# A change to a kernel

A Trainium2 kernel in raw Bass. Each change is traced through the code before it is run; then its result is given, and at the end why.

## The inputs

From the reference program:

~~~python
D_MODEL = 2048
BATCH = 1
SEQ = 256
DEPTH = 1
CTX_LEN = 256
GRID_W = 64
MIX_WIDTH = D_MODEL
MLSTM_HEAD_DIM = 128
MLSTM_HEADS = (MIX_WIDTH // 2) // MLSTM_HEAD_DIM
MLSTM_WIDTH = MLSTM_HEADS * MLSTM_HEAD_DIM
MLSTM_CHUNK = 128
DIFF_V_DIM = 128
DIFF_QK_DIM = DIFF_V_DIM // 2
DIFF_HEADS = (MIX_WIDTH - MLSTM_WIDTH) // DIFF_V_DIM
DIFF_WIDTH = DIFF_HEADS * DIFF_V_DIM
ROPE_FREQS = DIFF_QK_DIM // 4
ROPE_BASE = 10000.0
Q_BLOCK = 128
D_FF = 5632
CONV_W = 3
N_MOD = 6
EPS = 1e-6
OFF_MQ = 0
OFF_MK = MLSTM_WIDTH
OFF_MV = 2 * MLSTM_WIDTH
OFF_MO = 3 * MLSTM_WIDTH
OFF_MG = 4 * MLSTM_WIDTH
OFF_DQ = OFF_MG + 4 * MLSTM_HEADS
OFF_DK = OFF_DQ + DIFF_HEADS * 2 * DIFF_QK_DIM
OFF_DV = OFF_DK + DIFF_HEADS * 2 * DIFF_QK_DIM
IN_COLS = OFF_DV + DIFF_WIDTH
S5_WIDTH = D_MODEL // 4
S5_GROUP = 16
S5_GROUPS = S5_WIDTH // S5_GROUP
S5_STATE = 64
LRU_WIDTH = 3 * D_MODEL // 4
LRU_HEADS = 12
LRU_HEAD_DIM = LRU_WIDTH // LRU_HEADS
CONV_WIDTH = 4
LRU_C = 8.0
MOE_GROUPS = 4
def setup_inputs(seed=0):
    out = dict(first_inputs(seed))
    for name, value in second_inputs(seed + 1).items():
        if name != "x":
            out[name + "_2"] = value
    return out
def setup_inputs(seed=0):
    import zlib
    import numpy as np
    out = dict(_drawn_inputs(seed))
    spreads = {}
    factors = {'conv_qk_b': 19.947,
     'lambda_q1': 200.0,
     'conv_ffn_b': 3.16,
     'norm_mix_w_2': 2.921,
     'b_gate_2': 5.722,
     's5_lam_re_2': 200.0,
     's5_b_re_2': 2.706,
     's5_b_im_2': 2.87,
     's5_c_re_2': 2.853,
     's5_c_im_2': 3.734,
     's5_b_glu_2': 40.933,
     'lru_b_a_2': 26.463,
     'lru_b_x_2': 6.161,
     'b_router_group_2': 39.132,
     'b_router_expert_2': 35.013,
     'norm_final_w_2': 21.508,
     'lambda_q2': 2.678,
     'norm_ffn_w_2': 8.0}
    for name, (base, spread) in spreads.items():
        noise = np.random.default_rng([zlib.crc32(name.encode()), seed]).standard_normal(out[name].shape)
        drawn = base * np.exp(spread * noise) if base else spread * noise
        out[name] = __import__('jax').numpy.asarray(drawn.astype(out[name].dtype))
    for name, factor in factors.items():
        out[name] = (out[name] * factor).astype(out[name].dtype)
    return out
~~~

## The kernel

This version passes the check below. Parts that the changes do not touch are left out, as marked.

~~~python
import math
from contextlib import ExitStack
import numpy as np
import concourse.bass as bass
from concourse import mybir
F32 = mybir.dt.float32
F32R = mybir.dt.float32r
ALU = mybir.AluOpType
ACT = mybir.ActivationFunctionType
AX = mybir.AxisListType
P = 128
D = 2048
KT = D // P
T = 256
TT = T // P
NB = 512
# ... lines 17 to 29 left out
SLOT_K = 4
# ... lines 31 to 42 left out
C_ID, C_REV, C_MF, C_MB, C_ROT, C_PAIR, C_IOTA, C_ROW = 0, 128, 256, 384, 512, 640, 642, 658
# ... lines 44 to 76 left out
MOD_FIRST = 8
# ... lines 78 to 80 left out
class Gemm:
    def __init__(self, name, blocks, slots, dmas=1, stages=("free",)):
        self.name, self.blocks, self.slots, self.dmas, self.stages = name, blocks, slots, dmas, stages
CONV = ("a1", "free", "a2", "d2")
ROWS, ROWS_ADDED = ("free", "d1", "a2", "d2"), ("free", "a1", "d1", "a2", "d2")
GEMMS = [Gemm("mod", MOD_FIRST, 4),
         Gemm("mk", 2, 4, 1, CONV), Gemm("mv", 2, 4), Gemm("dk", 2, 4), Gemm("dv", 2, 4),
         Gemm("mq", 2, 4, 1, CONV), Gemm("dq", 2, 4), Gemm("mo", 2, 4),
         Gemm("wout", 4, 4, 1, ROWS)]
FFN_PARTS = [(0, 8), (8, 8), (16, 6)]
UP = ("a1", "free", "c1", "d1", "a2", "d2", "a3", "d3")
for _i, (_f, _n) in enumerate(FFN_PARTS):
# ... lines 93 to 101 stand in the diff
GEMMS += [Gemm("moe_up03", 8, 8, 2, MOE), Gemm("moe_down03", 4, 8)]
for _i in (1, 2):
    GEMMS += [Gemm(f"moe_up{_i}", 8, 4, 2, MOE), Gemm(f"moe_down{_i}", 4, 4)]
G = {g.name: g for g in GEMMS}
# ... lines 106 to 133 left out
    _g.b0, _g.base = _block, dict(_stage)
# ... lines 135 to 139 left out
KB = 1024
TWO_PI = 6.2831845
APPLY = {"h1": 0, "mix": 8, "ffn": 12, "mix2": 16, "lru": 20, "merged": 24, "moe": 28}
class Steps:
    def __init__(self, eng, sem):
        self.eng, self.sem, self.n, self.dyn = eng, sem, 0, 0
# ... lines 146 to 149 left out
def program(nc, A):
    ctx = ExitStack()
    base = (nc.sbuf_base + 63) // 64 * 64
    def at(name, shape, off, dt=F32):
        return nc.alloc_sbuf_tensor_at(name, shape, dt, offset=base + off)
    sem_of = {}
    def sem(name):
        if name not in sem_of:
            sem_of[name] = ctx.enter_context(nc.semaphore(name))
        return sem_of[name]
    with ctx:
        RAW = at("w_raw", [P, RING, SLOT_K, NB], 0)
        WHI = at("w_hi", [P, 2, SLOT_K, NB], 32 * KB, F32R)
        WLO = at("w_lo", [P, 2, SLOT_K, NB], 48 * KB, F32R)
        A0, B0 = 64 * KB, 128 * KB
# ... lines 165 to 183 left out
        HPAIR = at("h_pair", [P, KT, 2, T], A0, F32R)
        HHI, HLO = HPAIR[:, :, 0], HPAIR[:, :, 1]
        AHI = at("act_hi", [P, KT, T], A0 + 32 * KB, F32R)
        ALO = at("act_lo", [P, KT, T], A0 + 48 * KB, F32R)
# ... lines 188 to 246 left out
        LW = at("lru_w", [P, 2, 2, LH, P], A0 + 32 * KB)
        LR = at("lru_r", [P, LH, T], A0 + 40 * KB)
# ... lines 249 to 258 stand in the diff
        YLO = at("moe_y_lo", [P, NB], A0 + 6 * KB, F32R)
        A3 = at("moe_act_pack", [P, KT, P], A0 + 8 * KB, F32R)
# ... lines 261 to 288 left out
        CST = small("consts", [P, N_CONST])
        COL = small("cols", [P, N_COLS])
        MODC = small("mod_cols", [P, 96, 2])
# ... lines 292 to 305 left out
        SCALES = small("norm_scales", [P, 6, KT])
# ... lines 307 to 313 left out
        HALF = small("half_biases", [P, 72])
        RBIAS = small("router_bias", [P, 36])
        STAT = small("row_stats", [P, 48])
# ... lines 317 to 319 left out
        PS = ctx.enter_context(nc.psum_tensor("acc", [P, 8 * NB], F32))
        block = ctx.enter_context(nc.Block())
        def col(name, i=0, n=1):
            return COL[:, COL_AT[name][0] + i:COL_AT[name][0] + i + n]
# ... lines 324 to 334 left out
        stage_sem = {s: sem("blk_" + s) for s in ("free", "a1", "c1", "d1", "a2", "d2", "a3", "d3", "mt")}
# ... lines 336 to 346 left out
        def wait_block(eng, g, i, b):
            eng.wait_ge(slot_used, mult(i, 2 * g.slots) + (main_of(g, (b + 1) * g.slots - 1) + 1 + 2))
        def wait_stage(eng, st, g, i, b):
            eng.wait_ge(stage_sem[st], mult(i, 2) + (g.base.get(st, 0) + b + 1 + (2 if st == "free" else 0)))
        def all_free(eng, g):
            wait_stage(eng, "free", g, 0, g.blocks - 1)
        def to_hi(act, g, i, c):
# ... lines 354 to 361 left out
        def to_lo(dve, g, i, c):
# ... lines 363 to 382 left out
        def mod_sums_out(dve, w):
# ... lines 384 to 386 left out
            dve.tensor_tensor(MODC[:, 4 * MOD_FIRST + c0:4 * MOD_FIRST + c0 + n, 0], PS[:, at_:at_ + n],
                              col("b_mod", 4 * MOD_FIRST + c0, n), ALU.add).then_inc(sem("mod_rest"), 1)
# ... lines 389 to 406 left out
        def feed(eng, conv, g, stages, steps=None, per=0, beside=None, pre=2, last=None, begin=None, unroll=False, first=0):
            n, s = g.blocks, g.slots
            def work(i, b, prev):
                todo = list(stages)
                for q in range(s):
                    if b > 0 or q >= ahead(g):
                        conv(eng, g, i, b * s + q)
                    if beside and (n <= 4 or unroll or b == n - 1):
                        beside(b * s + q)
                    if begin and prev is None:
                        begin(q)
                    if q >= 1 and prev is not None and todo:
                        todo.pop(0)(g, i, prev)
                while prev is not None and todo:
                    todo.pop(0)(g, i, prev)
            if not first:
                work(0, 0, None)
            if n <= 4 or unroll:
                for b in range(max(first, 1), n):
                    work(0, b, b - 1)
            else:
                n0 = steps.n if steps else 0
                with eng.Fori(0, (n - 2) // 2) as i:
                    if steps:
                        steps.dyn = i * (2 * per)
                    work(i, 1, 0)
                    work(i, 2, 1)
                if steps:
                    assert steps.n == n0 + 2 * per, (g.name, steps.n - n0)
                    steps.dyn, steps.n = 0, n0 + per * (n - 2)
                work(0, n - 1, n - 2)
            if g.next:
                for c in range(min(ahead(g.next), pre)):
                    conv(eng, g.next, 0, c)
            for f in stages[:last]:
                f(g, 0, n - 1)
        def last_stages(c, g, stages):
            if c == 2:
                for f in stages[2:]:
                    f(g, 0, g.blocks - 1)
        def narrow(b, half=0):
            par = b % 2 + half
            return PS[:, par * 1024:par * 1024 + 1024].rearrange("p (j t) -> p j t", j=4)
        def wide(b):
            par = b % 2
# ... lines 452 to 458 stand in the diff
        def pair(g, b):
            par = (b + int(g.name[2])) % 2
            return PS[:, par * 2048:par * 2048 + 2048].rearrange("p (j v t) -> p j v t", j=4, v=2)
        def rows_of(g, b):
# ... lines 463 to 465 left out
            if g.name != "out2":
                return halves_of(g.b0 + b, TT)
# ... lines 468 to 486 left out
        hhi_ready, hlo_ready = sem("hhi_ready"), sem("hlo_ready")
        x_new = sem("x_new")
        @block.sync
        def _(sp):
# ... lines 491 to 539 left out
            def load(g, i, b, q, f):
# ... lines 541 to 545 left out
                for at0, n, w, row, c0 in f(mult(i, 2) + b, q):
# ... lines 547 to 554 left out
                    else:
                        sp.dma_start(RAW[:, r, :, at0:at0 + n],
                                     v[:, row, :, bass.ds(c0, n)]).then_inc(ring_in[r], 16)
# ... lines 558 to 587 left out
        def _(pool):
            pool.dma_start(COL[:], A["cols"]).then_inc(sem("cols_in"), 16)
            pool.dma_start(CST[:], A["consts"][:, 0:N_CONST]).then_inc(sem("tables_in"), 16)
            pool.dma_start(LAMV[:], A["lamv"].rearrange("p (k n) -> p k n", k=4)).then_inc(sem("tables_in"), 16)
            pool.dma_start(BG[:], A["b_gateT"]).then_inc(sem("tables_in"), 16)
            pool.dma_start(RBIAS[:], A["b_router"]).then_inc(sem("tables_in"), 16)
            pool.dma_start(WG[:], A["w_gates"].rearrange("p (k n) -> p k n", k=KT)).then_inc(sem("wg_in"), 16)
# ... lines 595 to 600 stand in the diff
            pool.dma_start(XF[:], A["xT"].rearrange("p (k t) -> p k t", k=KT)).then_inc(sem("x2_in"), 16)
            for n in range(2 * S5_TILES):
# ... lines 603 to 618 left out
            for s in range(ST_TILES):
# ... lines 620 to 630 left out
                pool.tensor_tensor(o[:, 0], o[:, 0], SM3[:, 1], ALU.subtract)
                pool.tensor_tensor(o[:, 1], o[:, 1], SM3[:, 0], ALU.add).then_inc(sem("s5_s"), 1)
                pool.wait_ge(sem("s5_s"), s + 1)
                if a == 3 and kt < 2:
                    table_in(kt + 2)
# ... lines 636 to 643 stand in the diff
        @block.scalar
        def _(act):
# ... lines 646 to 652 left out
            def out_scaled(ch):
                for k in range(4 * ch, 4 * ch + 4):
                    last = act.activation(OUTB[:, k], X[:, k], ACT.Identity, scale=col("norm_final", k))
# ... lines 656 to 658 left out
            act.wait_ge(sem("cols_in"), 16)
# ... lines 660 to 669 left out
                   .then_inc(stage_sem["free"], 1)
            def first_norm(m):
# ... lines 672 to 677 left out
                if m == SQ_SLOT + KT + 2:
# ... lines 679 to 681 left out
                    act.activation(WGH, WG[:], ACT.Copy).then_inc(sem("start_act"), 1)
            def h1_values(ch):
# ... lines 684 to 686 left out
                if ch >= 2:
                    act.wait_ge(hlo_ready, ch - 1)
                for j in range(4):
                    k = 4 * (ch // 2) + j
                    last = act.activation(TMPW[:, s, j], XIN[:, s, k, :], ACT.Identity,
                                          scale=SCALES[:, s, k:k + 1], bias=MODC[:, k, s:s + 1])
                last.then_inc(sem("h1_values"), 1)
            def h1_high(ch):
                k4 = slice(4 * (ch // 2), 4 * (ch // 2) + 4)
                act.wait_ge(sem("h1_values"), ch + 1)
                act.activation(H1HI[:, ch % 2, k4], TMPW[:, ch % 2], ACT.Copy).then_inc(hhi_ready, 1)
            def h1_direct(ch):
                act.wait_ge(sem("h1_scales"), ch // 2 + 1)
                act.wait_ge(sem("x_normed"), ch + 1)
                for k in range(4 * (ch // 2), 4 * (ch // 2) + 4):
                    last = act.activation(H1HI[:, ch % 2, k], XIN[:, ch % 2, k, :], ACT.Identity,
                                          scale=SCALES[:, ch % 2, k:k + 1], bias=MODC[:, k, ch % 2:ch % 2 + 1])
                last.then_inc(hhi_ready, 1)
# ... lines 705 to 728 left out
            def conv_in(dst, wide_, col0):
                def s1(g, i, b):
                    wait_block(act, g, i, b)
                    ps = (wide if wide_ else narrow)(g.b0 + b)
                    for j in range(4):
                        t = 4 * b + j
                        out = dst[:, t].rearrange("p s t -> p (s t)") if wide_ else dst[:, t]
                        last = act.activation(out, ps[:, j], ACT.Identity,
                                              bias=col("conv_qk_b", col0 + t), scale=col("conv_qk_w", 16 + col0 + t))
                    last.then_inc(stage_sem["a1"], 1)
# ... lines 739 to 745 left out
            def copy_out(dst, wide_, func=ACT.Copy, scale=1.0):
                def s1(g, i, b):
                    wait_block(act, g, i, b)
                    ps = (wide if wide_ else narrow)(g.b0 + b)
                    act.activation(dst(b), ps, func, scale=scale)\
                       .then_inc(stage_sem["free"], 1)
# ... lines 752 to 858 left out
                def s1(g, i, b):
                    ready(g, i, b)
                    if row == 0 and b == 0 and n == 0:
                        act.wait_ge(sem("xt_sq"), 4)
                    if row == 0 and b:
                        wait_stage(act, "a2", g, i, b - 1)
                    if row:
                        wait_stage(act, "a1" if n else "free", g, i, b)
                    for u in range(TT):
                        y = halves_of(g.b0 + b, TT)[:, u] if row == 0 and n == 0 else YT[:, b, u]
                        last = act.activation(JA[:, u], y, ACT.Square,
                                              accum_out=STAT[:, row + 4 * u + b:row + 4 * u + b + 1])
                    last.then_inc(stage_sem[st_], 1)
# ... lines 872 to 881 left out
                    squares(ps[:, 0], 0, 0).then_inc(stage_sem["free"], 1)
# ... lines 883 to 905 left out
            def turned_hi(n, scale, shift=None):
                for ch in range(4):
# ... lines 908 to 910 left out
                    for k in range(4):
# ... lines 912 to 914 left out
                        else:
                            last = act.activation(TMP[:, ch % 2, k], turned(ch)[:, k], ACT.Identity, scale=scale(kt),
                                                  bias=shift(kt))
# ... lines 918 to 922 left out
            feed(act, to_hi, G["wout"], [sum_squares(0, lambda g, i, b: wait_stage(act, "d1", g, i, b), "free", 0),
                                         sum_squares(0, lambda g, i, b: wait_stage(act, "d1", g, i, b), "a2", 8)],
                 beside=row_squares, pre=1, last=0)
# ... lines 926 to 928 left out
            def up_stages(part):
# ... lines 930 to 932 left out
                    act.activation(UR[:, b % 2], pair(g, b)[:, :, 1], ACT.Copy).then_inc(stage_sem["a1"], 1)
                def s1(g, i, b):
                    wait_stage(act, "free", g, i, b)
                    par = b % 2
                    for j in range(4):
                        t = (j // 2) * FT + j % 2 + 2 * (f0 + b)
                        w = COL_AT["conv_ffn_w"][0] + 2 * FT + t + mult(i, 4)
                        bb = COL_AT["conv_ffn_b"][0] + t + mult(i, 4)
                        last = act.activation(UC[:, par, j], UR[:, par, j], ACT.Identity,
                                              bias=COL[:, bass.ds(bb, 1)], scale=COL[:, bass.ds(w, 1)])
                    last.then_inc(stage_sem["c1"], 1)
# ... lines 944 to 970 left out
            for part in range(3):
# ... lines 972 to 980 left out
                                           .then_inc(stage_sem["free"], 1))]
                sums = [sum_squares(1, lambda g, i, b: wait_stage(act, "free", g, i, b), "a1", 0),
                        sum_squares(1, lambda g, i, b: wait_stage(act, "d1", g, i, b), "a2", 8)]
                feed(act, to_hi, G[f"down{part}"], (copy_y, [], sums)[part],
                     beside=lambda c: (last_stages(c, G[f"up{part}"], stages), s5_steps(c) if part == 0 else None),
# ... lines 986 to 991 left out
                act.activation(U5[:], narrow(g.b0 + b), ACT.Copy).then_inc(stage_sem["free"], 1)
            def x_out(g, i, b):
                wait_block(act, g, i, b)
                ps = narrow(g.b0 + b)
                for j in range(4):
                    t = 4 * b + j
                    last = act.activation(XC[:, t], ps[:, j], ACT.Identity, bias=col("lru_conv_b", t),
                                          scale=col("lru_conv_w", 36 + t))
                last.then_inc(stage_sem["a1"], 1)
            def y_out1(g, i, b):
# ... lines 1002 to 1004 left out
                act.activation(YSQ[:], narrow(g.b0 + b), ACT.Square).then_inc(sem("y_squared"), 1)
                act.wait_ge(sem("y_squared"), b + 1)
                act.activation(YSQ[:], YSQ[:], ACT.Identity, scale=0.044715, bias=1.0).then_inc(stage_sem["a1"], 1)
            def y_out2(g, i, b):
                wait_stage(act, "d1", g, i, b)
                act.activation(YSQ[:], YSQ[:], ACT.Tanh, scale=GELU_C).then_inc(stage_sem["a2"], 1)
# ... lines 1011 to 1013 left out
            def lru_in(n):
                if n:
                    act.wait_ge(sem("lru_out"), n)
# ... lines 1017 to 1026 left out
            def lru_exp(n):
                act.wait_ge(sem("lru_y"), n + 1)
                act.activation(LA[:], LR[:], ACT.Tanh)
                act.activation(LT[:], LR[:], ACT.Exp, scale=-2.0).then_inc(sem("lru_th"), 1)
                act.wait_ge(sem("lru_th"), n + 1)
                act.activation(LR[:], LR[:], ACT.Exp, scale=-1.0).then_inc(sem("lru_a"), 1)
# ... lines 1033 to 1035 left out
            def beside_gates(c):
# ... lines 1037 to 1039 left out
                if c == 1:
                    act.wait_ge(sem("s5_yt"), 1)
                    act.activation(Y5B[:], Y5B[:], ACT.Tanh, scale=GELU_C).then_inc(sem("s5_yth"), 1)
                if c == 3:
                    act.wait_ge(sem("s5_g"), 1)
                    act.wait_ge(sem("s5_s"), ST_TILES)
                    act.activation(GHI[:], Y5, ACT.Copy).then_inc(sem("s5_ghi"), 1)
# ... lines 1047 to 1052 left out
            def glu_out(g, i, b):
                wait_block(act, g, i, b)
                act.wait_ge(sem("start_dve"), 3)
                for j in range(4):
                    last = act.activation(Y5B[:, j], narrow(g.b0 + b)[:, j], ACT.Tanh, scale=0.5,
                                          bias=HALF[:, 32 + j:33 + j])
# ... lines 1059 to 1073 stand in the diff
                    act.wait_ge(sem("s5_out"), 1)
                    k4 = slice(4 * ((c + 1) % 4), 4 * ((c + 1) % 4) + 4)
                    act.activation(AHI[:, k4], OUT5[:, 4 * c:4 * c + 4], ACT.Copy).then_inc(hhi_ready, 1)
            feed(act, to_hi, G["gates0"], gate_out(0), beside=beside_gates)
            lru_root(2)
# ... lines 1079 to 1092 stand in the diff
                   .then_inc(sem("x_turned"), 1)
            def x_squares(b):
                if b:
# ... lines 1096 to 1104 left out
            def x_hi(b):
                act.wait_ge(sem("x_turned"), 2 * b + 2)
                for k in range(4 * b, 4 * b + 4):
# ... lines 1108 to 1113 stand in the diff
                if c % 4 == 1 and c > 8:
                    x_hi(c // 4 - 2)
            feed(act, to_hi, G["out2"], [], beside=beside_out2, pre=0)
# ... lines 1117 to 1126 left out
            def packed_hi(ch):
                act.wait_ge(sem("pack_values"), ch + 1)
                act.activation(PK3[:, 8 * ch:8 * ch + 8, 0:PACK], PKT[:, ch], ACT.Copy).then_inc(sem("sorted_hi"), 1)
# ... lines 1130 to 1136 left out
            def tanh_03(g, i, b):
                act.wait_ge(slot_used, mult(i, 2 * g.slots) + (main_of(g, (b + 1) * g.slots - 2) + 1 + 2))
# ... lines 1139 to 1141 left out
                act.activation(S3[:], pack_bank(b), ACT.Copy).then_inc(stage_sem["a2"], 1)
            def act_hi_03(g, i, b):
                wait_stage(act, "mt", g, i, b)
                act.activation(AHI[:, bass.ds(mult(i, 4) + 2 * b, 2)], bank(5).rearrange("p (j t) -> p j t", j=2), ACT.Copy)
                act.activation(TH3[:], bank(7, P), ACT.Tanh, scale=0.5).then_inc(stage_sem["a3"], 1)
            def y_hi_03(g, i, b):
# ... lines 1148 to 1150 left out
                act.activation(YHI[:], pack_bank(b), ACT.Copy).then_inc(sem("y_hi"), 1)
# ... lines 1152 to 1159 left out
            def y_hi(r):
                def s1(g, i, b):
                    wait_block(act, g, i, b)
                    act.wait_ge(sem("y_used"), 4 * r + b)
                    act.activation(YHI[:], halves_of(g.b0 + b, 1)[:, 0], ACT.Copy).then_inc(sem("y_hi"), 1)
# ... lines 1165 to 1198 left out
        def _(dve):
# ... lines 1200 to 1208 left out
            def split(b_hi, hi, lo, src):
                for ch in range(4):
                    sl = slice(4 * ch, 4 * ch + 4)
# ... lines 1212 to 1223 left out
                last.then_inc(stage_sem["d2"], 1)
# ... lines 1225 to 1232 left out
                    dve.sem_inc(stage_sem["free"], 1)
                    dve.sem_inc(stage_sem["a1"], 1)
# ... lines 1235 to 1244 left out
            def rows_out(n, g, scale=None):
# ... lines 1246 to 1253 left out
                wait_stage(dve, "d2", g, 0, 3)
# ... lines 1255 to 1273 left out
                for ch in range(4):
# ... lines 1275 to 1277 left out
                    dve.wait_ge(hhi_ready, at_ + ch + 1)
                    if scale is None:
                        sl = slice(4 * ch, 4 * ch + 4)
# ... lines 1281 to 1286 left out
                    last.then_inc(hlo_ready, 1)
            dve.memset(ONES[:], 1.0).then_inc(sem("ones"), 1)
            dve.wait_ge(sem("cols_in"), 16)
# ... lines 1290 to 1300 left out
            st(dve.tensor_tensor(c4[:, :, :, 1], C4F[:, 2:4], c4[:, :, :, 0].bitcast(F32), ALU.subtract))
            dve.tensor_copy(C4W[:].rearrange("p k (r v) -> p k r v", v=4),
                            C4[:].bitcast(F32).unsqueeze(2).broadcast_to([P, KT, P // 4, 4])).then_inc(sem("c_ready"), 1)
            dve.wait_ge(sem("tables_in"), 64)
            st(dve.tensor_tensor(LAMP[:], LAMV[:, 0:4:2], LAMV[:, 1:4:2], ALU.mult))
            dve.reduce_sum(LAM[:, 0:2], LAMP[:], axis=AX.X).then_inc(sem("start_dve"), 1)
# ... lines 1307 to 1313 stand in the diff
            def first_norm(m):
                if m == SQ_SLOT + KT + 1:
# ... lines 1316 to 1319 left out
                if 0 <= n < 8:
                    s, k4 = n % 2, slice(4 * (n // 2), 4 * (n // 2) + 4)
                    dve.tensor_tensor(XIN[:, s, k4], XIN[:, s, k4], RBW[:, s].unsqueeze(1).broadcast_to([P, 4, T]),
# ... lines 1323 to 1344 left out
            def h1_low(ch):
                k4 = slice(4 * (ch // 2), 4 * (ch // 2) + 4)
                dve.wait_ge(hhi_ready, ch + 1)
                dve.tensor_tensor(H1LO[:, ch % 2, k4], TMPW[:, ch % 2], H1HI[:, ch % 2, k4].bitcast(F32), ALU.subtract)\
                   .then_inc(hlo_ready, 1)
            for m, (name, c) in enumerate(FIRST):
# ... lines 1351 to 1356 left out
                if m == 28:
                    dve.wait_ge(sem("start_act"), 3)
                    dve.tensor_tensor(PICKG[:], CST[0:64, C_ID:C_ID + 32], CST[0:64, C_ID + 32:C_ID + 64], ALU.add)
                    dve.tensor_tensor(WGL, WG[:], WGH.bitcast(F32), ALU.subtract).then_inc(sem("start_dve"), 1)
# ... lines 1361 to 1403 left out
            def conv_edges(dst, wide_, col0):
                def s1(g, i, b):
                    wait_stage(dve, "a1", g, i, b)
                    ps = (wide if wide_ else narrow)(g.b0 + b)
                    for w, to, frm in ((0, slice(1, T), slice(0, T - 1)), (2, slice(0, T - 1), slice(1, T))):
                        for j in range(4):
                            t = 4 * b + j
                            if wide_:
                                p, o = ps[:, j].rearrange("p (s t) -> p s t", s=2)[:, :, frm], dst[:, t, :, to]
                            else:
                                p, o = ps[:, j, frm], dst[:, t, to]
                            last = dve.scalar_tensor_tensor(o, p, col("conv_qk_w", 16 * w + col0 + t), o, ALU.mult, ALU.add)
                        if w == 0:
                            st(last)
                    last.then_inc(stage_sem["free"], 1)
# ... lines 1419 to 1426 left out
                    dve.scalar_tensor_tensor(o, th, 1.0, o, ALU.add, ALU.mult).then_inc(stage_sem["d2"], 1)
# ... lines 1428 to 1619 left out
                       .then_inc(stage_sem["free"], 1)
                def s1(g, i, b):
                    wait_stage(dve, "c1", g, i, b)
                    par = b % 2
                    for w, to, frm in ((0, slice(1, T), slice(0, T - 1)), (2, slice(0, T - 1), slice(1, T))):
                        for j in range(4):
                            t = (j // 2) * FT + j % 2 + 2 * (f0 + b)
                            at_ = COL_AT["conv_ffn_w"][0] + 2 * FT * w + t + mult(i, 4)
                            last = dve.scalar_tensor_tensor(UC[:, par, j, to], UR[:, par, j, frm], COL[:, bass.ds(at_, 1)],
                                                            UC[:, par, j, to], ALU.mult, ALU.add)
                        if w == 0:
                            st(last)
                    last.then_inc(stage_sem["d1"], 1)
# ... lines 1633 to 1637 left out
                       .then_inc(stage_sem["d2"], 1)
# ... lines 1639 to 1646 left out
                dve.tensor_tensor(YT[:, b], rows_of(g, b), YT[:, b], ALU.add).then_inc(stage_sem["free"], 1)
# ... lines 1648 to 1748 left out
            for part in range(3):
# ... lines 1750 to 1755 left out
                feed(dve, to_lo, G[f"down{part}"], ([], [add_y], [add_y, scale_y, cross_sums])[part],
                     beside=lambda c: (last_stages(c, G[f"up{part}"], stages), s5_steps(c) if part == 0 else (s5_table(2 * c - 8), s5_table(2 * c - 7)) if part == 1 else None),
# ... lines 1758 to 1772 left out
                last.then_inc(stage_sem["free"], 1)
# ... lines 1774 to 1779 left out
                   .then_inc(stage_sem["free"], 1)
# ... lines 1781 to 1837 left out
            def lru_scan(n):
# ... lines 1839 to 1847 left out
                dve.scalar_tensor_tensor(y, LT[:], 0.25, y, ALU.mult, ALU.mult).then_inc(sem("lru_out"), 1)
            def beside_gates(c):
# ... lines 1850 to 1858 left out
                if c == 4:
                    dve.wait_ge(sem("s5_ghi"), 1)
                    dve.wait_ge(sem("s5_g"), 1)
                    dve.tensor_tensor(GLO[:], Y5, GHI[:].bitcast(F32), ALU.subtract).then_inc(sem("s5_glo"), 1)
# ... lines 1863 to 1868 left out
            def split_mixer(c):
                if c < 4:
                    k4 = slice(4 * ((c + 1) % 4), 4 * ((c + 1) % 4) + 4)
# ... lines 1872 to 1895 stand in the diff
            st(dve.scalar_tensor_tensor(Y5, Y5B[:], 1.0, Y5, ALU.add, ALU.mult))
# ... lines 1897 to 1914 stand in the diff
                dve.wait_ge(sem("xt"), 2 * b + 1)
                dve.tensor_copy(X[:, 4 * b:4 * b + 4, 0:P], bank(4).rearrange("p (j t) -> p j t", j=4))\
# ... lines 1917 to 1922 stand in the diff
                if c == 3:
                    dve.tensor_scalar(TRI[:], CSTR[:, C_MF:C_MF + P].bitcast(F32), 0.0, None, ALU.is_ge).then_inc(sem("tri"), 1)
# ... lines 1925 to 1929 left out
            def x_lo(b):
                dve.wait_ge(hhi_ready, APPLY["moe"] + b + 1)
                for k in range(4 * b, 4 * b + 4):
                    last = dve.scalar_tensor_tensor(HP0[:, k, 1], X[:, k], col("norm_ffn", k), HP0[:, k, 0].bitcast(F32),
                                                    ALU.mult, ALU.subtract)
                last.then_inc(hlo_ready, 1)
# ... lines 1936 to 1939 left out
                                             ALU.mult, ALU.add).then_inc(stage_sem["free"], 1)
# ... lines 1941 to 1945 left out
                    dve.sem_inc(stage_sem["free"], 1)
# ... lines 1947 to 1966 left out
            def router(c):
                if c == 5:
# ... lines 1969 to 1975 left out
                    dve.tensor_tensor(r(2, 4), gl, r(4, 1).broadcast_to([P, TT, 4]), ALU.subtract).then_inc(sem("r_shift"), 1)
# ... lines 1977 to 2073 left out
                dve.tensor_scalar(DG[:], II[:], SHARE[:, WINDOW[3], e8], None, ALU.mult).then_inc(stage_sem["free"], 1)
# ... lines 2075 to 2090 left out
                dve.tensor_tensor(x, narrow(g.b0 + b), x, ALU.add).then_inc(stage_sem["free"], 1)
# ... lines 2092 to 2098 left out
                       .then_inc(stage_sem["free"], 1)
# ... lines 2100 to 2106 left out
                def s1(g, i, b):
                    dve.wait_ge(sem("y_hi"), 4 * r_ + b + 1)
                    dve.tensor_tensor(YLO[:], halves_of(g.b0 + b, 1)[:, 0], YHI[:].bitcast(F32), ALU.subtract)\
                       .then_inc(stage_sem["free"], 1)
# ... lines 2111 to 2173 left out
        def _(pe):
            pe.sem_inc(slot_used, 2)
            pe.sem_inc(used_first, 2)
            pe.sem_inc(stage_sem["free"], 2)
# ... lines 2178 to 2192 left out
                pe.wait_ge(stage_sem["free"], free)
# ... lines 2194 to 2204 left out
            def blocks(g, products, beside=None, ready=None, head=0, first=0):
                def one(i, b):
                    pe.wait_ge(stage_sem["free"], mult(i, 2) + (g.base.get("free", 0) + b + 1))
                    w = 2 * (SUMMED + ("mq",)).index(g.name) + b if g.name in SUMMED or g.name == "mq" and b == 0 else 0
                    if w >= 2:
                        pe.wait_ge(sem("mod_rest"), w - 1)
                    for q in range(g.slots):
                        if ready:
                            ready(q)
                        slot(g, i, b, q, products(g, i, b))
                        if beside:
                            beside(b * g.slots + q)
                        if g.name in SUMMED and w and q == 1:
                            mod_sums(w - 1, g.base["free"] + b + 2)
                if head:
                    for b in range(head):
                        one(0, b)
                    ready = beside = None
                    with pe.Fori(0, (g.blocks - head) // 2) as i:
                        one(i, head)
                        one(i, head + 1)
                elif g.blocks >= 4 and 2 * g.slots % RING == 0 and not beside:
                    with pe.Fori(0, g.blocks // 2) as i:
                        one(i, 0)
                        one(i, 1)
                else:
                    for b in range(first, g.blocks):
                        one(0, b)
# ... lines 2233 to 2367 left out
                        pe.wait_ge(stage_sem["free"], b + 1)
# ... lines 2369 to 2559 left out
            here = weights_still(lambda k: HHI[:, k], lambda k: HLO[:, k], False)
            rows, inner_rows = by_window(HHI, HLO, TT), by_window(AHI, ALO, TT)
            def turn(n, ch):
# ... lines 2563 to 2567 left out
                if ch >= 2:
                    pe.wait_ge(hlo_ready, APPLY["ffn" if n == 0 else "mix2"] + ch - 1)
# ... lines 2570 to 2591 left out
            def s5_in(s):
# ... lines 2593 to 2596 left out
                rows = slice(32 * a, 32 * a + 32)
# ... lines 2598 to 2601 left out
            def s5_out(s):
# ... lines 2603 to 2611 left out
            def lru_gates(n):
                pe.wait_ge(sem("lw_in"), 16 * (n + 1) if n == 2 else 32)
                if n:
                    pe.wait_ge(sem("lru_ri"), n)
                for h in range(LH):
                    for v in range(2):
                        at_ = (4 + h) * NB + T * v
                        last = pe.matmul(PS[:, at_:at_ + T], LW[:, n % 2, v, h], XC[:, n * LH + h], start=True, stop=True)
                    last.then_inc(sem("lru_mm"), 1)
            def s5_beside(c):
# ... lines 2622 to 2625 left out
                if 0 <= c - 3 < ST_TILES:
                    s5_out(c - 3)
                if c == 22:
                    pe.wait_ge(sem("s5_yk"), S5_TILES)
                    lru_gates(0)
# ... lines 2631 to 2665 stand in the diff
                for u in range(TT):
                    if b == 3:
                        pe.wait_ge(sem("x_last"), u + 1)
                    for j in range(4):
                        k, at_ = 4 * b + j, (4 + u) * NB + P * j
                        last = pe.transpose(PS[:, at_:at_ + P], XTOK[:, u, P * k:P * k + P], ident)
                    last.then_inc(sem("xt"), 1)
            def x_logits(b):
                pe.wait_ge(sem("x_turned"), 2 * b + 2)
                pe.wait_ge(sem("wr_n"), 1)
                for j in range(4):
                    k = 4 * b + j
                    for u in range(TT):
                        last = pe.matmul(PS[:, 6 * NB + 36 * u:6 * NB + 36 * u + 36], X[:, k, P * u:P * u + P], WRN[:, k],
# ... lines 2680 to 2685 stand in the diff
                    x_logits(c // 4 - 1)
            blocks(G["out2"], rows, beside_out2, ready=by_chunk(APPLY["merged"]))
# ... lines 2688 to 2731 left out
            def up_03(g, i, b):
                ps, ps3 = halves_of(g.b0 + b, TT), pack_bank(b)
                def run(par, q, half, part):
                    for k in range(SLOT_K)[HALVES[half]]:
                        kt = SLOT_K * (q // 2) + k
                        first, end = q < 2 and k == 0, q >= g.slots - 2 and k == SLOT_K - 1
# ... lines 2738 to 2751 left out
            def down_03(g, i, b):
                ps, ps3 = narrow(g.b0 + b), pack_bank(b)
                def run(par, q, half, part):
                    for k in range(SLOT_K)[HALVES[half]]:
                        kt = SLOT_K * (q // 2) + k
                        first, end = q < 2 and k == 0, q >= g.slots - 2 and k == SLOT_K - 1
# ... lines 2758 to 2813 left out
                pe.wait_ge(stage_sem["free"], mult(i, 2) + (up.base["free"] + b + 1))
# ... lines 2815 to 2832 left out
                pe.wait_ge(stage_sem["free"], down.base["free"] + b + 1)
# ... lines 2834 to 2851 left out
                    pe.wait_ge(stage_sem["free"], mult(i, 2) + (up.base["free"] + b + 1))
# ... lines 2853 to 2869 left out
                    pe.wait_ge(stage_sem["free"], down.base["free"] + b + 1)
# ... lines 2871 to 2956 left out
~~~

## The check

Each version is built for the chip and then run in the instruction-level simulator with its race detector on. The run must end, and the outputs must be finite and agree with the reference within bounds. A version can fail by a data race, a semaphore race, a deadlock, NaN or inf, wrong values, a read of memory that it has not written, or a refusal by the build. The simulator fills memory that was never written with NaN and refuses most reads of bytes that still belong to an earlier tile.

## Change 1, to the kernel above

~~~diff
--- before.py
+++ after.py
@@ -93,9 +93,9 @@
     GEMMS += [Gemm(f"up{_i}", _n, 4, 2, UP), Gemm(f"down{_i}", 4, _n // 2, 1, ROWS_ADDED if _i == 2 else ("free",))]
 GEMMS += [Gemm("in_u", 1, 4), Gemm("in_x", 3, 4, 1, ("a1", "free")),
           Gemm("in_y", 3, 4, 1, ("a1", "d1", "a2", "free")),
-          Gemm("gates0", 2, 4), Gemm("glu", 1, 1)]
+          Gemm("gates0", 2, 4, 1, ("free", "a1")), Gemm("glu", 1, 1)]
 for _i in (1, 2, 3):
-    GEMMS += [Gemm(f"gates{_i}", 2, 4), Gemm(f"proj{_i - 1}", 1, 4, 1, ("free", "d2"))]
+    GEMMS += [Gemm(f"gates{_i}", 2, 4, 1, ("free", "a1")), Gemm(f"proj{_i - 1}", 1, 4, 1, ("free", "d2"))]
 GEMMS += [Gemm("proj3", 1, 4, 1, ("free", "d2"))]
 GEMMS += [Gemm("out2", 4, 4)]
 MOE = ("a2", "free", "mt", "a3", "d3")
@@ -249,10 +249,12 @@
         LI = at("lru_i", [P, LH, T], A0 + 44 * KB)
         LA = at("lru_a", [P, LH, T], A0 + 48 * KB)
         LT = at("lru_t", [P, LH, T], A0 + 52 * KB)
-        GT = [[at("gate_e0", [P, 4, T], B0 + 48 * KB), at("gate_e1", [P, 4, T], B0 + 56 * KB)],
-              [at("gate_o0", [P, 4, T], B0 + 16 * KB), at("gate_o1", [P, 4, T], B0 + 20 * KB)]]
-        PM = at("proj_m", [P, 2, 4, T], B0 + 24 * KB)
-        MG = at("merged", [P, KT, T], B0 + 32 * KB)
+        GT = [[at("gate_e0", [P, TT, NB], B0 + 48 * KB), at("gate_e1", [P, TT, NB], B0 + 56 * KB)],
+              [at("gate_o0", [P, TT, NB], B0 + 16 * KB), at("gate_o1", [P, TT, NB], B0 + 20 * KB)]]
+        GB = [at("gate_bias_e", [P, 2, NB], B0 + 60 * KB), at("gate_bias_o", [P, 2, NB], B0 + 52 * KB)]
+        GATE_ROWS = nc.dram_tensor("gate_bias_rows", (32, P), F32, kind="Internal").ap()
+        PM = at("proj_m", [P, 2, TT, NB], B0 + 24 * KB)
+        MG = at("merged_rows", [P, 4, TT, NB], B0 + 32 * KB)
         XTOK = at("x_tokens", [P, TT, D], B0 + 16 * KB)
         PK3 = at("moe_pack", [P, KT, P], A0, F32R)
         YHI = at("moe_y_hi", [P, NB], A0 + 4 * KB, F32R)
@@ -452,7 +454,10 @@
             return PS[:, par * 2048:par * 2048 + 2048].rearrange("p (j t) -> p j t", j=4)
         def proj_bank(k):
             at_ = 0 if k == 3 else 4 * NB
-            return PS[:, at_:at_ + 4 * NB].rearrange("p (j t) -> p j t", j=4)
+            return PS[:, at_:at_ + 4 * NB].rearrange("p (v w n) -> p v w n", v=2, w=TT)
+        def merged_bank(ch):
+            at_ = (0, 2, 6, 6)[ch] * NB
+            return PS[:, at_:at_ + 2 * NB].rearrange("p (j t) -> p j t", j=4)
         def halves_of(b, nw):
             par = b % 2
             return PS[:, par * 1024:par * 1024 + NB * nw].rearrange("p (w n) -> p w n", w=nw)
@@ -595,6 +600,8 @@
             wait_block(pool, G["dv"], 0, 1)
             pool.dma_start(ROPE[:], A["consts"][:, C_COS:C_SIN + T].rearrange("p (v t) -> p v t", v=2))\
                 .then_inc(sem("rope_in"), 16)
+            pool.wait_ge(sem("cols_in"), 16)
+            pool.dma_start(GATE_ROWS.rearrange("c p -> p c"), col("b_gate2", 0, 32), allow_slow_non_contiguous=True).then_inc(sem("gate_rows"), 16)
             pool.wait_ge(sem("rounded"), 1)
             pool.dma_start(NEGMP[32:32 + HEADS], NEGML[:]).then_inc(sem("neg_in"), 16)
             pool.wait_ge(sem("m_pv"), 2 * HEADS)
@@ -636,8 +643,19 @@
                 if s == 11:
                     for t in range(2):
                         pool.dma_start(LW[:, t], lw[:, :, LH * t:LH * t + LH, :]).then_inc(sem("lw_in"), 16)
+            def gate_bias(k):
+                for b in range(2):
+                    row = GATE_ROWS[16 * b + 4 * k:16 * b + 4 * k + 4].rearrange("c p -> (c p)")
+                    pool.dma_start(GB[k % 2][:, b], row.unsqueeze(0).broadcast_to([P, NB])).then_inc(sem("gate_bias"), 16)
+            pool.wait_ge(sem("gate_rows"), 16)
+            gate_bias(0)
             pool.wait_ge(sem("lru_mm"), LH)
             pool.dma_start(LW[:, 0], lw[:, :, 2 * LH:3 * LH, :]).then_inc(sem("lw_in"), 16)
+            pool.wait_ge(sem("s5_out"), 1)
+            gate_bias(1)
+            for k in (2, 3):
+                wait_stage(pool, "free", G[f"gates{k - 2}"], 0, 1)
+                gate_bias(k)
             pool.wait_ge(hlo_ready, APPLY["merged"] + 4)
             pool.dma_start(WR[:], A["w_router"].rearrange("p (k n) -> p k n", k=KT)).then_inc(sem("router_in"), 16)
             pool.dma_start(SLOTS[:], A["consts"][:, C_PLACE:C_PLACE + N_WIN * P]).then_inc(sem("router_in"), 16)
@@ -1059,15 +1077,8 @@
                 last.then_inc(stage_sem["free"], 1)
             def gate_out(k):
                 def s1(g, i, b):
-                    wait_block(act, g, i, b)
-                    if k >= 2:
-                        wait_stage(act, "free", G[f"proj{k - 2}"], 0, 0)
-                    if k == 1:
-                        act.wait_ge(sem("lru_out"), 3)
-                    for j in range(4):
-                        last = act.activation(GT[k % 2][b][:, j], narrow(g.b0 + b)[:, j], ACT.Tanh, scale=0.5,
-                                              bias=HALF[:, 16 * b + 4 * k + j:16 * b + 4 * k + j + 1])
-                    last.then_inc(stage_sem["free"], 1)
+                    wait_stage(act, "free", g, i, b)
+                    act.activation(GT[k % 2][b][:], GT[k % 2][b][:], ACT.Tanh, scale=0.5).then_inc(stage_sem["a1"], 1)
                 return [s1]
             def split_mixer(c):
                 if c < 4:
@@ -1079,14 +1090,15 @@
             feed(act, to_hi, G["glu"], [glu_out])
             feed(act, to_hi, G["gates1"], gate_out(1), beside=split_mixer)
             def split_merged(ch):
-                wait_stage(act, "d2", G[f"proj{ch}"], 0, 0)
-                wait_block(act, G["gates3"], 0, 1)
-                act.activation(HHI[:, 4 * ch:4 * ch + 4], MG[:, 4 * ch:4 * ch + 4], ACT.Copy).then_inc(hhi_ready, 1)
+                act.wait_ge(sem("merged_t"), ch + 1)
+                act.activation(HHI[:, 4 * ch:4 * ch + 4], merged_bank(ch), ACT.Copy).then_inc(hhi_ready, 1)
+            def beside_proj(k):
+                chunk = {(2, 2): 0, (2, 3): 1, (3, 2): 2}
+                return lambda c: split_merged(chunk[k, c]) if (k, c) in chunk else None
             for k in range(4):
-                feed(act, to_hi, G[f"proj{k}"], [], beside=lambda c: split_merged(c - 1) if k == 3 and c >= 1 else None)
+                feed(act, to_hi, G[f"proj{k}"], [], beside=beside_proj(k))
                 if k < 2:
                     feed(act, to_hi, G[f"gates{k + 2}"], gate_out(k + 2))
-            split_merged(3)
             def x_features(b):
                 act.wait_ge(sem("xt"), 2 * b + 2)
                 act.activation(X[:, 4 * b:4 * b + 4, P:T], bank(5).rearrange("p (j t) -> p j t", j=4), ACT.Copy)\
@@ -1108,6 +1120,8 @@
                     last = act.activation(HP0[:, k, 0], X[:, k], ACT.Identity, scale=col("norm_ffn", k))
                 last.then_inc(hhi_ready, 1)
             def beside_out2(c):
+                if c == 2:
+                    split_merged(3)
                 if c % 4 == 3 and c > 4:
                     x_features(c // 4 - 1)
                     x_squares(c // 4 - 1)
@@ -1307,7 +1321,7 @@
             dve.wait_ge(sem("start_act"), 2)
             st(dve.tensor_tensor(LAM[:, 4:5], LAM[:, 2:3], LAM[:, 3:4], ALU.subtract))
             dve.tensor_scalar(LAM[:, 5:6], LAM[:, 4:5], 0.2, -1.0, ALU.add, ALU.mult)
-            for dst, name, n in ((0, "b_gate2", 32), (32, "b_glu", 4), (36, "lru_b_a", 12), (48, "lru_b_x", 12)):
+            for dst, name, n in ((32, "b_glu", 4), (36, "lru_b_a", 12), (48, "lru_b_x", 12)):
                 dve.tensor_scalar(HALF[:, dst:dst + n], col(name, 0, n), 0.5, None, ALU.mult)
             dve.scalar_tensor_tensor(HALF[:, 60:72], col("lru_lambda", 0, 12), -1.0, col("lru_lambda", 0, 12), ALU.mult, ALU.max)\
                .then_inc(sem("start_dve"), 1)
@@ -1872,24 +1886,35 @@
                     dve.wait_ge(hhi_ready, APPLY["lru"] + c + 1)
                     dve.tensor_tensor(ALO[:, k4], OUT5[:, 4 * c:4 * c + 4], AHI[:, k4].bitcast(F32), ALU.subtract)\
                        .then_inc(hlo_ready, 1)
+            def gate_in(k):
+                def s1(g, i, b):
+                    wait_block(dve, g, i, b)
+                    dve.wait_ge(sem("gate_bias"), 32 * (k + 1))
+                    if k >= 2:
+                        wait_stage(dve, "free", G[f"proj{k - 2}"], 0, 0)
+                    if k == 1:
+                        dve.wait_ge(sem("lru_out"), 3)
+                    dve.tensor_tensor(GT[k % 2][b][:], halves_of(g.b0 + b, TT),
+                                      GB[k % 2][:, b].unsqueeze(1).broadcast_to([P, TT, NB]), ALU.add)\
+                       .then_inc(stage_sem["free"], 1)
+                return [s1]
             def proj_out(k):
                 def s1(g, i, b):
                     wait_block(dve, g, i, b)
-                    wait_stage(dve, "free", G[f"gates{k}"], 0, 1)
+                    wait_stage(dve, "a1", G[f"gates{k}"], 0, 1)
                     ps = proj_bank(k)
                     if k:
                         wait_stage(dve, "d2", G[f"proj{k - 1}"], 0, 0)
                     for v in range(2):
-                        last = dve.scalar_tensor_tensor(PM[:, v], GT[k % 2][v][:], 1.0, ps[:, :, T * v:T * v + T],
-                                                        ALU.add, ALU.mult)
+                        last = dve.scalar_tensor_tensor(PM[:, v], GT[k % 2][v][:], 1.0, ps[:, v], ALU.add, ALU.mult)
                     last.then_inc(stage_sem["free"], 1)
                 def s2(g, i, b):
                     wait_stage(dve, "free", g, i, b)
                     dve.wait_ge(hlo_ready, APPLY["lru"] + 4)
-                    dve.tensor_tensor(MG[:, 4 * k:4 * k + 4], PM[:, 0], PM[:, 1], ALU.add)\
+                    dve.tensor_tensor(MG[:, k], PM[:, 0], PM[:, 1], ALU.add)\
                        .then_inc(stage_sem["d2"], 1)
                 return [s1, s2]
-            feed(dve, to_lo, G["gates0"], [], beside=beside_gates)
+            feed(dve, to_lo, G["gates0"], gate_in(0), beside=beside_gates)
             lru_scan(2)
             feed(dve, to_lo, G["glu"], [])
             wait_stage(dve, "free", G["glu"], 0, 0)
@@ -1897,18 +1922,18 @@
             dve.wait_ge(sem("lru_out"), 3)
             dve.tensor_scalar(Y5, Y5, 0.5, None, ALU.mult).then_inc(sem("s5_out"), 1)
             dve.wait_ge(sem("s5_out"), 1)
-            feed(dve, to_lo, G["gates1"], [], beside=split_mixer)
+            feed(dve, to_lo, G["gates1"], gate_in(1), beside=split_mixer)
             def split_merged(ch):
                 sl = slice(4 * ch, 4 * ch + 4)
                 dve.wait_ge(hhi_ready, APPLY["merged"] + ch + 1)
-                dve.tensor_tensor(HLO[:, sl], MG[:, sl], HHI[:, sl].bitcast(F32), ALU.subtract).then_inc(hlo_ready, 1)
+                dve.tensor_tensor(HLO[:, sl], merged_bank(ch), HHI[:, sl].bitcast(F32), ALU.subtract).then_inc(hlo_ready, 1)
+            def beside_proj(k):
+                chunk = {(2, 2): 0, (2, 3): 1, (3, 2): 2}
+                return lambda c: split_merged(chunk[k, c]) if (k, c) in chunk else None
             for k in range(4):
-                feed(dve, to_lo, G[f"proj{k}"], proj_out(k),
-                     beside=lambda c: split_merged(c - 1) if k == 3 and c >= 1 else None)
+                feed(dve, to_lo, G[f"proj{k}"], proj_out(k), beside=beside_proj(k))
                 if k < 2:
-                    feed(dve, to_lo, G[f"gates{k + 2}"], [])
-            wait_stage(dve, "d2", G["proj3"], 0, 0)
-            split_merged(3)
+                    feed(dve, to_lo, G[f"gates{k + 2}"], gate_in(k + 2))
             def x_features(b):
                 if b == 3:
                     dve.wait_ge(sem("x_last"), 2)
@@ -1917,6 +1942,8 @@
                    .then_inc(sem("x_turned"), 1)
             def beside_out2(c):
                 if c == 2:
+                    split_merged(3)
+                if c == 4:
                     dve.wait_ge(sem("router_in"), 32)
                     dve.tensor_tensor(WRN[:], WR[:], col("norm_ffn", 0, KT).unsqueeze(2).broadcast_to([P, KT, 36]), ALU.mult)\
                        .then_inc(sem("wr_n"), 1)
@@ -2631,35 +2658,50 @@
             blocks(G["in_u"], here, lambda c: turn(1, c + 2) if c < 2 else None, ready=by_chunk(APPLY["mix2"]))
             blocks(G["in_x"], here, s5_beside)
             blocks(G["in_y"], here, lambda c: s5_beside(12 + c))
-            blocks(G["gates0"], here, lambda c: lru_gates(1) if c == 2 else lru_gates(2) if c == 5 else None)
+            blocks(G["gates0"], rows, lambda c: lru_gates(1) if c == 2 else lru_gates(2) if c == 5 else None)
             pe.wait_ge(sem("s5_glo"), 1)
             blocks(G["glu"], weights_still(lambda k: GHI[:, k], lambda k: GLO[:, k], False))
-            blocks(G["gates1"], here)
+            blocks(G["gates1"], rows)
             def proj(k):
                 def products(g, i, b):
-                    ps = proj_bank(k)
                     def run(par, q, half, part):
+                        ps = proj_bank(k)[:, 1 if q else 0]
                         for kk in range(SLOT_K)[HALVES[half]]:
                             kt = SLOT_K * q + kk
-                            end = q == g.slots - 1 and kk == SLOT_K - 1
-                            for j in range(4):
-                                out, w = ps[:, j, 0:T] if q == 0 else ps[:, j, T:2 * T], slice(P * j, P * j + P)
+                            first, end = q < 2 and kk == 0, q in (0, g.slots - 1) and kk == SLOT_K - 1
+                            for u in range(TT):
+                                t = slice(P * u, P * u + P)
                                 if part == HIGH:
-                                    pe.matmul(out, WHI[:, par, kk, w], AHI[:, kt], start=q == 0 and kk == 0, stop=False)
-                                    last = pe.matmul(out, WHI[:, par, kk, w], ALO[:, kt], start=False, stop=False)
+                                    pe.matmul(ps[:, u], AHI[:, kt, t], WHI[:, par, kk], start=first, stop=False)
+                                    last = pe.matmul(ps[:, u], ALO[:, kt, t], WHI[:, par, kk], start=False, stop=False)
                                 else:
-                                    last = pe.matmul(out, WLO[:, par, kk, w], AHI[:, kt], start=False, stop=end)
+                                    last = pe.matmul(ps[:, u], AHI[:, kt, t], WLO[:, par, kk], start=False, stop=end)
                         return last
                     return run
                 return products
+            def turn_merged(ch):
+                wait_stage(pe, "d2", G[f"proj{ch}"], 0, 0)
+                if ch < 2:
+                    wait_stage(pe, "free", G["gates3"], 0, 1)
+                if ch == 2:
+                    wait_stage(pe, "free", G["proj2"], 0, 0)
+                if ch == 3:
+                    pe.wait_ge(hlo_ready, APPLY["merged"] + 3)
+                for j in range(4):
+                    for u in range(TT):
+                        last = pe.transpose(merged_bank(ch)[:, j, P * u:P * u + P], MG[:, ch, u, P * j:P * j + P], ident)
+                last.then_inc(sem("merged_t"), 1)
+            def beside_proj(k):
+                chunk = {(2, 1): 0, (2, 2): 1, (3, 1): 2}
+                return lambda c: turn_merged(chunk[k, c]) if (k, c) in chunk else None
             pe.wait_ge(hlo_ready, APPLY["lru"] + 4)
             pe.wait_ge(sem("lru_ri"), 3)
             for k in range(4):
                 if k == 3:
-                    wait_stage(pe, "free", G["gates3"], 0, 1)
-                blocks(G[f"proj{k}"], proj(k))
+                    pe.wait_ge(hlo_ready, APPLY["merged"] + 2)
+                blocks(G[f"proj{k}"], proj(k), beside_proj(k))
                 if k < 2:
-                    blocks(G[f"gates{k + 2}"], here)
+                    blocks(G[f"gates{k + 2}"], rows)
             def x_tokens(b):
                 if b < 3:
                     wait_stage(pe, "free", G["out2"], 0, b)
@@ -2680,6 +2722,8 @@
                                          start=k == 0 and u == 0, stop=k == KT - 1 and u == TT - 1)
                 last.then_inc(sem("r_mm"), 1)
             def beside_out2(c):
+                if c == 1:
+                    turn_merged(3)
                 if c % 4 == 1 and c > 4:
                     x_tokens(c // 4 - 1)
                 if c % 4 == 3 and c > 4:
~~~

### Trace

1. Hunks in order.
- GEMMS: `gates0..3` gain stages `("free", "a1")`.
- Buffers: `GT` [P,2,512] (4 KB each) at B0+48, 56, 16, 20 KB. `GB` (4 KB) at B0+60 and B0+52. New DRAM `GATE_ROWS`. `PM` B0+24..32, `MG` B0+32..48.
- Banks: `proj_bank` is viewed (v, w, n). `merged_bank` starts at banks 0, 2, 6, 6.
- Pool: writes `GATE_ROWS` (`gate_rows`), then `gate_bias(0..3)`, each two DMAs on the one semaphore `gate_bias`.
- Scalar: `gate_out` becomes an in-place Tanh after "free". `split_merged` reads PSUM after `merged_t`.
- Vector: the HALF copy of `b_gate2` goes. `gate_in(k)` adds the bias from PSUM. `MG` is written by rows, and `split_merged` moves earlier for chunks 0 to 2.
- Tensor: gates use `rows`. Proj has activations stationary. `turn_merged` transposes `MG`.

2. Sizes: [P,2,512] fp32 is 4096 B. Even GT holds 48..52 and 56..60, with GB at 60..64 and 52..56. Odd GT holds 16..24, PM 24..32, MG 32..48. No overlap among these. What held 52..56 and 60..64 earlier is in lines left out, so nothing is concluded from it.

3. Proj operands. Stationary `AHI[:, kt, t]` is 128 columns and moving `WHI[:, par, kk]` is 512, one bank of output. For k=0, q=0 writes banks 4 and 5 (v=0, u=0,1), and q=1..3 write 6 and 7. `first` is q<2 with kk=0, so each bank starts its group once: q=0 for v=0, q=1 for v=1. A start clears its own bank only, as the Trainium skill's PSUM page describes, so the groups do not disturb each other. The vector side reads `ps[:, v]` as [P,2,512], which matches GT and PM.

4. Do the gate stages keep their PSUM and GT safe? gates0 b0: `wait_block(dve...)`, bias wait 32, then GT from `halves_of`, free++. Scalar waits for free before Tanh and increments a1; `proj_out` waits for a1 of b=1. The wait for `proj{k-2}` free and the `lru_out` wait moved into `gate_in`, so reuse of GT is still guarded. `here` to `rows` changes the layout to tokens by columns. The body of `by_window` is left out, but the name fits `rows_of`, which returns `halves_of` for the gates.

5. "free" now comes from vector for gates and from scalar for glu. Could the glu increment precede gates0 b=1's? Scalar runs `gate_out(0)` for b=1, which waits for that free, before `feed(glu)`. After it, vector executes `wait_stage(dve, "free", G["glu"], 0, 0)` before gates1. The increments are therefore ordered.

6. Merged banks. During proj2 (banks 4..7), c=1 turns chunk 0 into banks 0,1 and c=2 chunk 1 into 2,3, both after gates3's free. Scalar reads chunk 0 at c=2, chunk 1 at c=3. Tensor waits `hlo_ready` merged+2 before proj3 writes banks 0..3, so both readers are done. Chunk 2 goes to 6,7 at proj3 c=1, after proj2's free; chunk 3 goes to 6,7 after merged+3. Scalar precedes vector on each chunk by `hhi_ready`, so those two reads do not meet on one bank.

7. Does out2 block on chunk 3? Tensor turns it after slot 1; scalar and vector split it at their c=2. Slots 0 and 1 need chunks 0 and 1 if `by_chunk` counts per slot (its body is left out). Slot 3's weights are converted after the split. No cycle shows in printed lines. Banks used by out2 come from the unseen end of `rows_of`, so 6,7 in use there cannot be judged.

8. `GATE_ROWS`: pool waits `cols_in` 16 before the store, then `gate_rows` 16 before the first load. The broadcast source may repeat. Row 16b+4k..+4 gives 512 values, matching half b, group k. The store and load are ordered.

9. Now the `gate_bias` counts. Each call adds 2×16 = 32. Vector waits 32, 64, 96, 128. k=0: pool issues two DMAs, then `pool.wait_ge(sem("s5_out"), 1)`. Vector increments `s5_out` after the whole gates0 feed, which waited 32. So k=0 has landed before k=1 is issued.

10. k=1 and k=2: pool issues `gate_bias(1)`, then the loop's first trip waits `wait_stage(pool, "free", G["gates0"], 0, 1)`. When was that met? Vector's gates0 b=1 stage runs before glu and before the `s5_out` increment, so the count is already there. Pool issues `gate_bias(2)` at once, with nothing waiting on k=1's 64. Four DMAs, worth +64 above 32, are in flight on one semaphore.

11. Vector in gates1 waits `gate_bias` ≥ 64. Can increments from k=2 meet that? The Trainium skill's DMA page says the 16 engines finish independently, completion is not FIFO, and two in-flight DMAs sharing a semaphore let later completions fill the earlier one's count. For instance 30 of k=1's increments plus 2 of k=2's make 64 while a piece of `GB[1]` has not landed. No other wait protects `GB[1]` before `gate_in(1)` reads it. The suspicion holds.

12. k=3 by contrast: it waits for gates1's b=1 free, signalled by vector only after its 64 wait; k=2 may still be in flight there, as nothing waits 96 before issuing k=3. Vector's 96 wait in gates2 thus has the same weakness. `GB` reuse itself is guarded by the frees.

13. Weighing: bank handover, stage counts and shapes close on the printed lines. The `gate_bias` wait at 64 can be met by increments of k=2's DMAs on every schedule's ordering relation, even where timing would happen to deliver right data. The forecast is a semaphore race at that wait. The remaining doubt is whether the detector treats DMAs on one queue as ordered.

Verdict before the run: it fails with a semaphore race (chance of passing: 27 in 100).

### Result

The version failed with a semaphore race.

~~~text
SemaphoreRace: DVE (I-9873) waits for semaphore $149 gate_bias >= 64, which can be met by Pool (I-2367) (incremented it to 48), Pool (I-2368) (incremented it to 64) and also by Pool (I-2370) (incremented it to 80), Pool (I-2371) (incremented it to 96): on hardware the wait may pass after either.
~~~

## Trying a fix

Steps 10 and 11 found it: I-2367 and I-2368 are `gate_bias(1)`, reaching 48 and 64; I-2370 and I-2371 are `gate_bias(2)`, reaching 80 and 96, unordered with DVE I-9873's wait. Step 12's 96 wait has the same slip, so both loop trips need the preceding landing.

~~~diff
--- before.py
+++ after.py
@@ -656,4 +656,5 @@
             for k in (2, 3):
                 wait_stage(pool, "free", G[f"gates{k - 2}"], 0, 1)
+                pool.wait_ge(sem("gate_bias"), 32 * k)
                 gate_bias(k)
             pool.wait_ge(hlo_ready, APPLY["merged"] + 4)
~~~

Pool now waits for 64 before issuing k=2 and 96 before k=3, so later increments follow every increment that the vector waits count. Those waits depend only on DMAs already issued, so they close no cycle, and no semaphore is added. What could still fail is a fault hidden behind this one: earlier owners of the `GB` bytes, or banks 6 and 7 during out2, rest on left-out lines. Chance of passing: 66 in 100.

The patched version passed the check.

The run confirms the order on `gate_bias`: with 64 waited for before k=2 and 96 before k=3, the check passes; it was not run on a chip. The two trips were not tested separately. This cures the fault and gives up the possible overlap of k=1's loads with k=2's and of k=2's with k=3's. "both loop trips need the preceding landing" is too strong: separate semaphores for successive calls would also keep the counts apart.

## Why change 1 failed

For DMA increments such as these, a wait for a count is safe from a later increment only if that increment is ordered after the wait, or after all the increments that the wait counts. The Trainium skill's DMA page gives the ground: the 16 engines finish independently, so issue order supplies neither. Before the change the bias came from `HALF` columns, with no such loads. A chip can be harmed: vector may read `GB[1]` before its bias row has fully landed.

The trace in hindsight. Steps 9 to 11 decided it, and they hold: k=0 is drained, k=1 and k=2 can be in flight together, and 32 + 30 + 2 = 64. The message settles step 13's doubt: the checker does not take issue on one queue as an order between these DMAs' increments. Step 12's second weakness, the 96 wait with k=3 in flight, is absent from the patched version. Step 4 rested on the left-out `by_window` and step 7 on `by_chunk` and the end of `rows_of`; step 2 left earlier contents open. Step 13's claim that bank handover, stage counts and shapes "close on the printed lines" is therefore too strong. The patched version's pass shows that the checker found no fault there.

To carry over. When a change adds repeated DMAs or other increments on one counting semaphore, check for each wait whether every increment that it does not count is ordered after the wait, or after all the increments that it counts; either is enough. An issuing guard that an earlier event has already met before the preceding loads are issued gives no separation from those loads.
